# A change to a kernel

A Trainium2 kernel in raw Bass. Each change is traced through the code before it is run; then its result is given, and at the end why.

## The inputs

From the reference program:

~~~python
D_MODEL = 1024
BATCH = 1
SEQ = 256
DEPTH = 2
N_MIXERS = 2
N_META = 16
D_FF = 2816
CONV_WIDTH = 3
HEAD_DIM = 64
V_DIM = 2 * HEAD_DIM
N_HEADS = D_MODEL // (2 * HEAD_DIM)
ROT_DIM = HEAD_DIM // 4
ROPE_THETA = 500000.0
Q_BLOCK = 128
FRONT_PAD = Q_BLOCK - N_META
N_CONV_LAYERS = (DEPTH + N_MIXERS - 1) // N_MIXERS
N_ATTN_LAYERS = DEPTH // N_MIXERS
NORM_EPS = 1e-6
SUBLN_EPS = 1e-5
NEG_INF = -1e30
DEPTH_2 = 1
HEAD_DIM_2 = 128
DSA_HEADS = 4
MOBA_HEADS = 4
IDX_HEADS = 8
IDX_DIM = 64
DSA_TOPK_MAX = 256
MOBA_BLOCK = 256
MOBA_TOPK = 3
D_FF_2 = -(-8 * D_MODEL // 768) * 256
ROPE_THETA_2 = 10000.0
EPS = 1e-6
NEG = -1e30
DSA_Q_BLOCK = 128
MOBA_Q_BLOCK = 32
DSA_W = DSA_HEADS * HEAD_DIM_2
MOBA_W = MOBA_HEADS * HEAD_DIM_2
IN_SIZES = (DSA_W, DSA_W, DSA_W, IDX_HEADS * IDX_DIM, IDX_DIM, IDX_HEADS,
            MOBA_W, MOBA_W, MOBA_W, D_MODEL, D_MODEL)
IN_W = sum(IN_SIZES)
N_MOD = 6
_drawn_inputs = setup_inputs
def setup_inputs(seed=0):
    out = dict(first_inputs(seed))
    for name, value in second_inputs(seed + 1).items():
        if name != "x":
            out[name + "_2"] = value
    return out
def setup_inputs(seed=0):
    import zlib
    import numpy as np
    out = dict(_drawn_inputs(seed))
    spreads = {}
    factors = {'attn_subln_g': 4.648,
     'ln_ffn2': 3.121,
     'b_mod_2': 3.16,
     'g_mix_norm_2': 8.0,
     'g_ffn_norm_2': 6.875,
     'g_q_dsa_2': 8.0,
     'g_k_dsa_2': 8.0,
     'g_q_moba_2': 8.0,
     'g_k_moba_2': 8.0}
    for name, (base, spread) in spreads.items():
        noise = np.random.default_rng([zlib.crc32(name.encode()), seed]).standard_normal(out[name].shape)
        drawn = base * np.exp(spread * noise) if base else spread * noise
        out[name] = __import__('jax').numpy.asarray(drawn.astype(out[name].dtype))
    for name, factor in factors.items():
        out[name] = (out[name] * factor).astype(out[name].dtype)
    return out
~~~

## The kernel

This version passes the check below. Parts that the changes do not touch are left out, as marked.

~~~python
import math
from contextlib import ExitStack
import numpy as np
import concourse.bass as bass
from concourse import mybir
F32, F32R, BF16 = mybir.dt.float32, mybir.dt.float32r, mybir.dt.bfloat16
ACT = mybir.ActivationFunctionType
ALU = mybir.AluOpType
AX = mybir.AxisListType
P = 128
D = 1024
KT = D // P
SEQ, META = 256, 16
TOK = SEQ + META
FF = 2816
FT = FF // P
UNIT = 2048
RING = 4
GROUP = 4
# ... lines 20 to 24 left out
TOPK = min(256, SEQ // 4)
IDX_SCALE = (IDX_HEADS ** -0.5) * (64 ** -0.5)
MOD_UNITS = 24
MOD_PARTS = 4
MOD_PER = MOD_UNITS // MOD_PARTS
COPIED = 5
WARM = 20
H_PARTS = ((0, 2), (2, 4), (4, 8))
PITCH = 320
# ... lines 34 to 37 left out
V_GFFN = V_GMIX + 8
V_GQK = V_GFFN + 8
# ... lines 40 to 42 left out
V_ALL = V_LAM + 4
# ... lines 44 to 50 left out
        self.name, self.units, self.tiles, self.T = name, units, tiles, tokens
        self.cols = SEQ + 2 if name == "gate_up" and plan["u"] > N_SHIFTED else tokens
        self.u0, self.t0 = plan["u"], plan["t"]
        self.tail = tail
# ... lines 55 to 59 left out
        self.shift = plan["shift"]
# ... lines 61 to 86 left out
    def evicted(self, t):
        return t - self.e_shift
# ... lines 89 to 92 left out
    def bank(self, t):
        first = 2 * GROUP if self.name == "w_in" else GROUP
        return (t - self.t0) % 4 if self.quad and t >= self.t0 + first else (t + self.shift) % 8
def build(nc, w_units, mod_units, x_in, vectors, constants, tables2, out):
    ctx = ExitStack()
    with ctx:
# ... lines 99 to 103 left out
        stages = {}
# ... lines 105 to 128 left out
        assert n_units % RING == 0
        S0, I0, E0, A0, X0 = {}, {}, {}, {}, {}
        silus = given = events = a_tiles = x_tiles = 0
# ... lines 132 to 138 stand in the diff
        used_by = plan["used"]
        H_UP4 = 6 * KT
        a_bytes = FT * PITCH * 4
# ... lines 142 to 160 left out
        KB = 1024
# ... lines 162 to 167 left out
        qi = at("qi", 28 * KB, [P, 4, SEQ])
        gates = at("gates", 32 * KB, [P, 16, SEQ])
# ... lines 170 to 174 left out
        tab = at("tab", 56 * KB, [P, 4, SEQ])
# ... lines 176 to 180 left out
        w_hi = sb("w_hi", [P, RING, UNIT], F32R)
        w_lo = sb("w_lo", [P, RING, UNIT], F32R)
        h = sb("h", [P, KT, TOK])
        mod = sb("mod", [P, 48])
# ... lines 185 to 187 left out
        x_hi = nc.alloc_sbuf_tensor_at("x_hi", [P, KT, PITCH], F32R, offset=x_at)
        x_lo = nc.alloc_sbuf_tensor_at("x_lo", [P, KT, PITCH], F32R, offset=x_at + x_bytes)
# ... lines 190 to 192 left out
        pair_a = sb("pair_a", [P, 2, TOK])
        pair_b = sb("pair_b", [P, 2, TOK])
# ... lines 195 to 202 left out
        rstd = norm_part("rstd", 12 * TOK + 64, [P, TOK])
        ki = norm_part("ki", 0, [P, SEQ])
        wi_T = norm_part("wi_T", KB, [P, SEQ])
# ... lines 206 to 208 left out
        vec = sb("vec", [P, V_ALL])
        g_out = sb("g_out", [P, 49])
        gain2 = sb("gain2", [P, 16])
# ... lines 212 to 215 left out
        small = sb("small", [P, 4, 8])
# ... lines 217 to 226 left out
        ps = ctx.enter_context(nc.psum_tensor("ps", [P, 8, 512], F32))
        raw_loaded = [sem(f"raw_loaded{i}") for i in range(RING)]
# ... lines 229 to 231 left out
        mask_loaded, tables_loaded, rope1_loaded = sem("mask_loaded"), sem("tables_loaded"), sem("rope1_loaded")
        mod_loaded, out_stored = [sem(f"mod_loaded{i}") for i in range(2)], sem("out_stored")
        S = {n: sem(n) for n in (
# ... lines 235 to 241 stand in the diff
            "scored", "max_ready", "probs_ready", "weights_ready", "p_turned", "pT_ready", "pv_done", "o_evicted",
            "rows_done", "row_sums", "row_scaled", "row_products", "row_roped", "rows_turned", "rows_stored",
            "tab_scaled", "tab_turned", "tab_stored",
            "idx_scored", "idx_relu", "idx_used", "sel_ready", "gate_ready",
            "vec_chain")}
        class Count:
            def __init__(self):
                self.n = {}
            def up(self, name, k=1):
                self.n[name] = self.n.get(name, 0) + k
                return self.n[name]
            def now(self, name):
                return self.n.get(name, 0)
        QK_GROUP, V_GROUP = (0, 2, 3, 5), (1, 4)
        ROW_BANKS = ((0, 1), (2, 3))
        ROW_V, ROW_QK = (0, 3), (1, 2, 4, 5)
        ROW_GAIN, ROW_ROOTS = (2, 3, 0, 1), (0, 1, 3, 4)
# ... lines 259 to 269 stand in the diff
            sp.dma_start(vec[:, :], vectors).then_inc(vectors_loaded, 16)
# ... lines 271 to 324 left out
        def _(pe):
            c = Count()
            def three_pass(dst, slot, col, hi, lo, start, stop):
                wh, wl = w_hi[:, slot, col:col + P], w_lo[:, slot, col:col + P]
                pe.matmul(dst, wh, hi, start=start, stop=False)
                pe.matmul(dst, wh, lo, start=False, stop=False)
                return pe.matmul(dst, wl, hi, start=False, stop=stop)
            def hi_passes(dst, slot, col, hi):
                pe.matmul(dst, w_hi[:, slot, col:col + P], hi, start=True, stop=False)
                pe.matmul(dst, w_lo[:, slot, col:col + P], hi, start=False, stop=False)
# ... lines 335 to 345 left out
                pe.wait_ge(S["tile_evicted"], n + shift)
# ... lines 347 to 392 left out
                                ins.then_inc(S["tile_done"], 1)
# ... lines 394 to 414 left out
                                ins.then_inc(S["tile_done"], 1)
# ... lines 416 to 448 left out
                            ins.then_inc(S["tile_done"], 1)
# ... lines 450 to 453 left out
            def row_sums(T, bank):
                pe.wait_ge(S["sumsq_ready"], c.up("sumsq_ready"))
                pe.matmul(ps[:, bank, 0:T], ones, sq_sum[:, 0:T], start=True, stop=True).then_inc(S["stats_done"], 1)
                c.up("sq_ready", KT)
                c.up("std_ready")
# ... lines 459 to 478 left out
            def stats(st, nx, evict=True, filler=8):
                if evict:
                    pe.wait_ge(S["f_ready"], c.up("f_ready", COPIED))
                column_sums_split(nx.T, st.bank(st.t0))
                keep_busy(st, 5)
                spread(nx.T, spread_bank(nx))
                keep_busy(st, filler)
            def mod_sums(part, bank, columns):
                pe.wait_ge(S["mod_used"], MOD_PER * (part + 1))
                for n in columns:
                    ins = pe.matmul(ps[:, bank, 288 + n:289 + n], mod_acc[part][:, n // 2, (n % 2) * P:(n % 2) * P + P],
                                    ones[:, 0:1], start=True, stop=True)
                if columns[-1] == 2 * MOD_PER - 1:
                    ins.then_inc(S["mod_psum"], 1)
# ... lines 493 to 538 left out
                        ins.then_inc(S["tile_done"], 1)
# ... lines 540 to 601 left out
                pe.wait_ge(S["tile_evicted"], qkv.evicted(qkv.t0 + GROUP * (V_GROUP[g] + 1)))
# ... lines 603 to 613 left out
                pe.wait_ge(S["tile_evicted"], qkv.evicted(qkv.t0 + GROUP * QK_GROUP[g] + (2 if g > 0 and m < 2 else 4)))
# ... lines 615 to 711 left out
                pe.wait_ge(S["tile_evicted"], attn_out.evicted(attn_out.t0))
# ... lines 713 to 738 left out
                    ins.then_inc(S["tile_done"], 1)
# ... lines 740 to 774 left out
            stats(attn_out, stages["up", 3])
# ... lines 776 to 805 stand in the diff
                ins.then_inc(S["rotated"], 1)
                ki_rotated.append(c.up("rotated"))
            ki_rotated = []
            def rotate(matrix, src, r):
                bank7_free()
# ... lines 811 to 817 stand in the diff
                n = P * (qt + 1)
# ... lines 819 to 821 left out
                for b, i in enumerate(heads):
                    rows = slice(64 * (i % 2), 64 * (i % 2) + 64)
                    col = b // 2 * n
# ... lines 825 to 827 left out
            def turn_tab(n):
                bank7_free()
                pe.wait_ge(S["tab_scaled"], n + 1)
                for comp in range(2):
                    for qt in range(2):
                        at_col = (2 * comp + qt) * P
                        ins = pe.transpose(ps[:, 7, at_col:at_col + P], gates[:, 2 * n + comp, qt * P:(qt + 1) * P], ident)
                ins.then_inc(S["tab_turned"], 1)
                c.up("tab_turned")
            def turn_rows(n, qt):
                bank7_free()
                pe.wait_ge(S["row_roped"], 2 * n + qt + 1)
                for m in range(HEADS2):
                    ins = pe.transpose(ps[:, 7, m * P:(m + 1) * P], row_out[:, qt, m, :], ident)
                ins.then_inc(S["rows_turned"], 1)
                c.up("rows_turned")
            def rows(j, between):
                for half in range(2):
# ... lines 846 to 855 stand in the diff
                        elif k == 0 and j == 1 and qt == 0:
                            pe.wait_ge(S["mod_evicted"], MOD_PARTS)
                        elif k == 0 and j == 1:
# ... lines 859 to 861 left out
                        dst = ps[:, ROW_BANKS[j % 2][qt], :]
# ... lines 863 to 906 left out
            def turn_p2(s):
                n = s % 2 + 1
                pe.wait_ge(S["weights_ready"], c.up("weights_ready"))
                pe.wait_ge(S["pT_ready"], c.now("p_turned"))
                for comp in range(2):
                    for kt in range(n):
                        col = (comp * n + kt) * P
                        ins = pe.transpose(ps[:, 6, col:col + P], pair_b[:, comp, kt * P:(kt + 1) * P], ident)
                ins.then_inc(S["p_turned"], 1)
                c.up("p_turned")
            def values2(s):
                which, pair, n = s // 4, s // 2 % 2, s % 2 + 1
# ... lines 919 to 922 left out
                for comp in range(2):
                    for kt in range(n):
                        ins = pe.matmul(ps[:, 7, comp * P:comp * P + P], v[:, kt, 2 * pair + comp, :],
# ... lines 926 to 939 stand in the diff
                2: [lambda: scores2(1), lambda: turn_p2(0)], 3: [lambda: values2(0)],
                4: [lambda: scores2(2), lambda: turn_p2(1)], 5: [lambda: values2(1)],
                6: [lambda: scores2(3), lambda: turn_p2(2)], 7: [lambda: values2(2)]})
            rows(5, {
                0: [lambda: turn_p2(3)], 2: [lambda: values2(3)],
                3: [lambda: turn_rows(2, 0)], 4: [lambda: turn_rows(2, 1)]})
# ... lines 946 to 958 stand in the diff
            bank7_free()
# ... lines 960 to 965 left out
        def _(dve):
            c = Count()
            nxt = [0]
            def chain(ins):
                ins.then_inc(S["vec_chain"], 1)
# ... lines 971 to 976 left out
            def split_to(u_end):
                while nxt[0] < min(u_end, n_units):
                    if quarters[0]:
                        low_piece(4 - quarters[0])
                    else:
                        low_part(nxt[0])
                        nxt[0] += 1
            def low_piece(n):
                u, first = nxt[0], quarters[0]
                quarters[0] = (first + n) % 4
                cols = slice(first * UNIT // 4, (first + n) * UNIT // 4)
                if first == 0:
                    dve.wait_ge(S["hi_ready"], u + 1)
                ins = dve.tensor_tensor(w_lo[:, u % RING, cols], raw[:, u % RING, cols],
                                        w_hi[:, u % RING, cols].bitcast(F32), ALU.subtract)
                if first + n == 4:
                    ins.then_inc(S["lo_ready"], 1)
                    nxt[0] += 1
            def low_half():
                low_piece(2 if quarters[0] % 2 == 0 else 1)
            def bcast(row, T, n=2):
                return row[:, 0:T].unsqueeze(1).broadcast_to([P, n, T])
# ... lines 999 to 1006 left out
                dve.wait_ge(S["tile_done"], t + 2 + 8 * i)
                dve.tensor_tensor(gate, ps[:, b:b + 2, 0:C], bcast(rstd, C), ALU.mult).then_inc(S["tile_evicted"], 2)
                dve.wait_ge(S["tile_done"], t + 4 + 8 * i)
                dve.tensor_tensor(up, ps[:, b + 2:b + 4, 0:C], bcast(rstd, C), ALU.mult).then_inc(S["tile_evicted"], 2)
                dve.wait_ge(S["tile_evicted"], st.evicted(t + 4) + 8 * i)
# ... lines 1012 to 1061 left out
            def mod_evict(part, bank):
                cols = slice(2 * MOD_PER * part, 2 * MOD_PER * (part + 1))
                dve.wait_ge(S["mod_psum"], part + 1)
                dve.tensor_tensor(mod[:, cols], ps[:, bank, 288:288 + 2 * MOD_PER],
                                  vec[:, V_BMOD + 2 * MOD_PER * part:V_BMOD + 2 * MOD_PER * (part + 1)],
                                  ALU.add).then_inc(S["mod_evicted"], 1)
# ... lines 1068 to 1073 left out
            def add_square(m, T, last=7):
                if m == 0 or m > last:
                    return
                dve.wait_ge(S["sq_ready"], c.now("sq_ready") + m + 1)
                first = sq[:, 0, 0:T] if m == 1 else sq_sum[:, 0:T]
                if m > 1:
                    dve.wait_ge(S["sq_used"], c.now("sq_used") + m - 1)
                dve.tensor_tensor(sq_sum[:, 0:T], first, sq[:, m % 2, 0:T], ALU.add)\
                   .then_inc(S["sq_used" if m < last else "sumsq_ready"], 1)
            def squares_done(last=7):
                c.up("sq_ready", 8)
                c.up("sq_used", last - 1)
            def root(T, between=None):
                n = 2 if T == 2 * P else 3
                dve.wait_ge(S["std_ready"], c.up("std_ready"))
                dve.reciprocal(r_col[:, 0:n], std_col[:, 0:n]).then_inc(S["rstd_columns"], 1)
                if between is not None:
# ... lines 1091 to 1100 stand in the diff
                if normed:
                    for m in range(8):
                        add_square(m, T, last=6)
                        if m < COPIED:
                            dve.wait_ge(S["sq_ready"], c.now("sq_ready") + m + 1)
                            dve.tensor_copy(f[:, m, 0:T], ps[:, st.bank(st.t0 + m), 0:T]).then_inc(S["f_ready"], 1)
                    squares_done(last=6)
                    c.up("f_ready", COPIED)
# ... lines 1109 to 1126 stand in the diff
                        if m >= 2:
                            dve.wait_ge(S["h_ready"], n_h + m - 1)
                        if m >= COPIED:
                            dve.wait_ge(S["f_kept"], c.up("f_kept"))
                        dve.tensor_tensor(pair_a[:, m % 2, 0:T], f[:, m, 0:T], spread[:, 0:T], ALU.mult)\
# ... lines 1132 to 1138 stand in the diff
                            dve.wait_ge(S["vec_chain"], n_v + m + 1)
                        else:
                            scaled = ps[:, src.bank(src.t0 + m), 0:T]
                            dve.wait_ge(S["tile_done"], src.t0 + m + 1)
# ... lines 1143 to 1149 stand in the diff
                           .then_inc(S["x_ready"], 1)
                    if between is not None and m in between:
                        between[m]()
                if update:
# ... lines 1154 to 1179 stand in the diff
                if nx.cols > nx.T:
                    dve.memset(rstd[:, nx.T:nx.cols], 1.0)
                dve.reciprocal(rstd[:, 0:nx.T], rstd[:, 0:nx.T]).then_inc(S["rstd_kept"], 1)
# ... lines 1183 to 1186 left out
                dve.wait_ge(S["rstd_kept"], c.up("rstd_kept"))
# ... lines 1188 to 1265 left out
                        dve.wait_ge(S["tile_done"], t + 2 + 2 * q)
                        dve.tensor_tensor(dst[:, :, :], ps[:, b + 2 * q:b + 2 * q + 2, 0:TOK], bcast(rstd, TOK),
                                          ALU.mult).then_inc(S["tile_evicted"], 2)
                    dve.wait_ge(S["tile_evicted"], conv.evicted(t + 4))
# ... lines 1270 to 1287 left out
                        dve.wait_ge(S["tile_done"], t + 2 + 2 * q)
# ... lines 1289 to 1291 left out
                                          ALU.mult).then_inc(S["tile_evicted"], 2)
                        dve.wait_ge(S["tile_evicted"], conv.evicted(t + 2 + 2 * q))
# ... lines 1294 to 1318 left out
                    dve.wait_ge(S["tile_done"], t + m + 2)
# ... lines 1320 to 1323 left out
                    ins.then_inc(S["tile_evicted"], 2)
                dve.wait_ge(S["tile_evicted"], st.evicted(t + 2 * pairs[-1] + 2))
# ... lines 1326 to 1360 left out
                dve.tensor_tensor(x, x, cos1, ALU.mult).then_inc(S["vec_chain"], 1)
# ... lines 1362 to 1473 left out
            gate_up(3, mod_work)
# ... lines 1475 to 1481 stand in the diff
                if r is None:
                    swapped = ps[:, 3, 0:SEQ]
                else:
                    x, dst = x[:, 2 * r:2 * r + 2, :], dst[:, 2 * r:2 * r + 2, :]
# ... lines 1486 to 1493 left out
                dve.tensor_tensor(x, x, cos, ALU.mult).then_inc(S["vec_chain"], 1)
# ... lines 1495 to 1498 left out
            def idx_add(r):
# ... lines 1500 to 1502 left out
                src = (work1, work2)[r % 2][:, :, :].rearrange("p a n -> p (a n)")
# ... lines 1504 to 1512 left out
            def take_best(qt, times):
                x = score[:, qt, 0:P * (qt + 1)]
                for _ in range(times):
                    chain(dve.max(top8[:, :], x))
                    chain(dve.match_replace(x, top8[:, :], x, TAKEN))
            def select(qt):
                n = P * (qt + 1)
                x = score[:, qt, 0:n]
# ... lines 1521 to 1530 stand in the diff
                dst = q_col[:, n // 2, :] if n % 2 == 0 else head_col[:, 8 + first:8 + end]
                dve.reciprocal(dst, head_col[:, first:end]).then_inc(S["head_columns"], 1)
            def row_rope(n, qt):
                if n % 2 == 0:
                    j = ROW_QK[n]
                    src = ps[:, ROW_BANKS[j % 2][qt], :].rearrange("p (a n) -> p a n", a=HEADS2)
                    dve.wait_ge(S["row_sums"], 2 * n + qt + 1)
                else:
                    src = row_k[:, qt, :, :]
# ... lines 1540 to 1543 left out
                straight, crossed, dst = row_parts[:, 0, :, :], row_parts[:, 1, :, :], row_out[:, qt, :, :]
                cos, sin = (bcast(row_tab[:, n, comp, qt, :], P, HEADS2) for comp in range(2))
                dve.tensor_tensor(straight, src, cos, ALU.mult).then_inc(S["vec_chain"], 1)
# ... lines 1547 to 1551 left out
                half = P // 2
# ... lines 1553 to 1558 left out
            def normalise(s):
                n = P * (s % 2 + 1)
                col = factors()
                dve.wait_ge(S["p_turned"], c.now("p_turned"))
                for comp in range(2):
                    ins = dve.tensor_scalar(pair_b[:, comp, 0:n], pair_a[:, comp, 0:n], col[:, 6 + comp:7 + comp],
                                            None, ALU.mult)
                ins.then_inc(S["weights_ready"], 1)
# ... lines 1567 to 1585 stand in the diff
            low_half()
            idx_add(0)
            low_half()
# ... lines 1589 to 1604 stand in the diff
            row_roots(1, 1)
# ... lines 1606 to 1675 left out
                dve.wait_ge(S["tile_done"], t + 2)
                dve.tensor_tensor(gates[:, m:m + 2, :], ps[:, dsa.bank(t):dsa.bank(t) + 2, 0:SEQ], gates[:, m:m + 2, :],
                                  ALU.mult).then_inc(S["tile_evicted"], 2)
# ... lines 1679 to 1683 left out
                    dve.wait_ge(S["tile_done"], t + 2)
                    dve.tensor_tensor(gates[:, 8 + m:10 + m, :], ps[:, moba.bank(t):moba.bank(t) + 2, 0:SEQ], gates[:, 8 + m:10 + m, :],
                                      ALU.mult).then_inc(S["tile_evicted"], 2)
                if 1 <= n < 5:
                    m = 2 * (n - 1)
                    dve.wait_ge(S["tile_evicted"], moba.evicted(moba.t0 + m + 2))
# ... lines 1690 to 1704 left out
                dve.wait_ge(S["tile_done"], last.t0 + m + 1)
# ... lines 1706 to 1708 left out
        def _(act):
# ... lines 1710 to 1715 left out
                    act.wait_ge(S[name], n + (8 if name == "tile_done" else 2) * i)
# ... lines 1717 to 1729 left out
            def split_to(u_end):
                while nxt[0] < min(u_end, n_units):
                    high_part(nxt[0])
                    nxt[0] += 1
# ... lines 1734 to 1736 left out
                act.wait_ge(S["tile_evicted"], st.evicted(t + 2) + 8 * i)
# ... lines 1738 to 1762 left out
            def square(m, src, T):
                if m >= 2:
                    act.wait_ge(S["sq_used"], c.now("sq_used") + max(1, m - 2))
                act.activation(sq[:, m % 2, 0:T], src, ACT.Square).then_inc(S["sq_ready"], 1)
            def table(func):
                act.activation(eps[:, 2:3], eps[:, 0:1], func)
            def wide_root(T, bank):
                act.wait_ge(S["stats_done"], c.up("stats_done"))
                act.activation(rstd[:, 0:T], ps[:, bank, 0:T], ACT.Sqrt, bias=eps[:, 0:1], scale=1.0 / D)\
                   .then_inc(S["std_ready"], 1)
            def root(T, bank):
                act.wait_ge(S["stats_done"], c.up("stats_done"))
# ... lines 1775 to 1781 stand in the diff
                table(ACT.Sqrt)
                if normed:
                    for m in range(8):
                        act.wait_ge(S["tile_done"], st.t0 + m + 1)
# ... lines 1786 to 1788 left out
                    c.up("sq_used", 5)
# ... lines 1790 to 1811 stand in the diff
                split_to(nx.u0 + 5)
# ... lines 1813 to 1916 left out
            def split():
                split_to(nxt[0] + 1)
# ... lines 1919 to 1991 left out
            subln_hi(3)
# ... lines 1993 to 1999 stand in the diff
                for m in range(HEADS2):
                    ins = act.activation(f[:, m, qt * P:(qt + 1) * P], ps[:, ROW_BANKS[j % 2][qt], m * P:(m + 1) * P], ACT.Square,
                                         accum_out=row_sum[:, 4 * qt + m:4 * qt + m + 1])
                ins.then_inc(S["row_sums"], 1)
            def row_std(n, qt=None):
                cols = slice(0, 8) if qt is None else slice(4 * qt, 4 * qt + 4)
                act.wait_ge(S["row_sums"], 2 * n + (2 if qt is None else qt + 1))
                act.wait_ge(S["head_columns"], 3 + ROW_ROOTS[n] + (qt or 0))
                bias, scale = (eps[:, 3:4], 1.0) if n % 2 == 0 else (eps[:, 0:1], 1.0 / P)
                act.activation(head_col[:, cols], row_sum[:, cols], ACT.Sqrt, bias=bias, scale=scale)\
                   .then_inc(S["head_std"], 1)
            def row_scale(n, qt):
# ... lines 2012 to 2015 left out
                for m in range(HEADS2):
                    ins = act.activation(row_k[:, qt, m, :], ps[:, ROW_BANKS[j % 2][qt], m * P:(m + 1) * P], ACT.Identity,
                                         scale=head_col[:, 8 + 4 * qt + m:9 + 4 * qt + m])
# ... lines 2019 to 2024 left out
            def store_tab(n):
                act.wait_ge(S["tab_turned"], n + 1)
                act.activation(row_tab[:, n, :, :, :], ps[:, 7, :].rearrange("p (a b n) -> p a b n", a=2, b=2),
                               ACT.Copy).then_inc(S["tab_stored"], 1)
            def relu(r):
                act.wait_ge(S["idx_scored"], r + 1)
                if r == 2:
                    act.wait_ge(S["idx_used"], 1)
                dst = (work1, work2)[r % 2][:, :, :].rearrange("p (b a) n -> p b (a n)", b=2)
                act.activation(dst, ps[:, 4:6, :], ACT.Relu).then_inc(S["idx_relu"], 1)
# ... lines 2035 to 2053 left out
                   .then_inc(S["o_evicted"], 1)
            def branch_hi(which):
# ... lines 2056 to 2078 stand in the diff
            store_rows(0, 1)
            row_squares(1, 0)
# ... lines 2081 to 2143 left out
                act.wait_ge(S["tile_evicted"], w_in.evicted(w_in.t0 + GROUP * (k + 3)))
# ... lines 2145 to 2180 left out
        half = dim // 2
# ... lines 2182 to 2219 left out
    small = np.concatenate([key, key, w[:, 2112:2120], np.zeros((D, 120), np.float32)], axis=1)
# ... lines 2221 to 2253 left out
~~~

## The check

Each version is built for the chip and then run in the instruction-level simulator with its race detector on. The run must end, and the outputs must be finite and agree with the reference within bounds. A version can fail by a data race, a semaphore race, a deadlock, NaN or inf, wrong values, a read of memory that it has not written, or a refusal by the build. The simulator fills memory that was never written with NaN and refuses most reads of bytes that still belong to an earlier tile.

## Change 1, to the kernel above

~~~diff
--- before.py
+++ after.py
@@ -132,7 +132,7 @@
         for key, n_silu, n_event, n_tiles, x in (
                 (("up", 0), 11, 11, FT, 8), ("conv_in", 0, 4, 8, 8), (("up", 1), 11, 11, FT, 8),
                 (("up", 2), 11, 11, FT, 8), ("qkv", 0, 4, 8, 8), (("up", 3), 11, 11, FT, 8),
-                ("w_in", 0, 2, 8, 8), ("br", 0, 4, 8, 0), (("up", 4), 11, 11, FT, 8)):
+                ("w_in", 0, 2, 8, 16), ("br", 0, 4, 8, 0), (("up", 4), 11, 11, FT, 8)):
             S0[key], I0[key], E0[key], A0[key], X0[key] = silus, given, events, a_tiles, x_tiles
             given += n_event if key != "w_in" else 0
             silus, events, a_tiles, x_tiles = silus + n_silu, events + n_event, a_tiles + n_tiles, x_tiles + x
@@ -235,7 +235,7 @@
             "hi_ready", "lo_ready", "hi_piece", "lo_piece", "eps_ready", "lam_product", "warm_ready", "warmed", "weights_used", "tile_done", "tile_evicted",
             "x_hi_ready", "x_ready", "shift_ready", "act_in_ready", "a_hi_ready", "a_ready", "silu_done",
             "sq_ready", "sq_used", "sumsq_ready", "stats_done", "std_ready", "rstd_columns", "rstd_spread", "rstd_kept", "f_ready", "f_kept",
-            "h_ready", "full_ready", "head_columns", "head_spread",
+            "h_ready", "full_ready", "full_kept", "entry_ready", "head_columns", "head_spread",
             "silu_c_ready", "mod_first", "mod_used", "mod_psum", "mod_evicted", "lam_in", "lam_sums", "lam_exp",
             "turned", "v_stored", "rotated", "rotation_read", "normed_heads", "roped", "qk_ready",
             "head_sq", "head_sums", "head_std",
@@ -259,11 +259,11 @@
         def end_of(st):
             return st.u0 + st.units
         def side_bank(st):
-            return (st.t0 + st.shift + 7) % 8
+            return 3 if st.name == "w_in" else (st.t0 + st.shift + 7) % 8
         def mod_bank(st):
             return (st.t0 + st.shift + 6) % 8
         def spread_bank(st):
-            return (st.t0 + st.shift + COPIED - 1) % 8
+            return 2 if st.name == "w_in" else (st.t0 + st.shift + COPIED - 1) % 8
         block = ctx.enter_context(nc.Block())
         @block.sync
         def _(sp):
@@ -776,30 +776,51 @@
             gate_up(3, X0["up", 3])
             k_outer(stages["down", 3], a_of[SEQ], A0["up", 3])
             w_in = stages["w_in"]
-            stats(stages["down", 3], w_in, filler=60)
-            stats(stages["down", 3], w_in, evict=False, filler=10)
-            def small_group():
-                u = w_in.u0
-                pe.wait_ge(S["lo_ready"], u + 1)
+            stats(stages["down", 3], w_in)
+            def entry_groups():
+                u, C = w_in.u0, SEQ + 2
+                def small(k, m):
+                    return ps[:, m, 0:C], u % RING, (k * 2 + m) * P
+                def query(k, m):
+                    return ps[:, GROUP + m, 0:C], (u + 1 + k // 4) % RING, (k % 4 * GROUP + m) * P
+                pe.wait_ge(S["lo_ready"], u + 2)
+                pe.wait_ge(S["x_hi_ready"], X0["w_in"] + 1)
+                for m in range(2):
+                    hi_passes(*small(0, m), x_hi[:, 0, 0:C])
+                for m in range(GROUP):
+                    hi_passes(*query(0, m), x_hi[:, 0, 0:C])
                 for k in range(KT):
+                    if k == 4:
+                        pe.wait_ge(S["lo_ready"], u + 3)
                     pe.wait_ge(S["x_ready"], X0["w_in"] + k + 1)
-                    for m in range(2):
-                        if k == 0:
-                            wait_bank(w_in, w_in.t0 + m)
-                        ins = three_pass(ps[:, m, 0:SEQ], u % RING, (k * 2 + m) * P, x_hi[:, k, 0:SEQ],
-                                         x_lo[:, k, 0:SEQ], k == 0, k == KT - 1)
-                        if k == KT - 1:
-                            ins.then_inc(S["tile_done"], 2)
-                    if 1 <= k < 7:
-                        mod_sums(3, 2, range(2 * k - 2, 2 * k))
+                    if k == 0:
+                        for dst, slot, col in [small(0, m) for m in range(2)] + [query(0, m) for m in range(GROUP)]:
+                            pe.matmul(dst, w_hi[:, slot, col:col + P], x_lo[:, 0, 0:C], start=False, stop=False)
+                    else:
+                        for m in range(2):
+                            ins = three_pass(*small(k, m), x_hi[:, k, 0:C], x_lo[:, k, 0:C], False, k == KT - 1)
+                            if k == KT - 1:
+                                ins.then_inc(S["tile_done"], 2)
+                        for m in range(GROUP):
+                            ins = three_pass(*query(k, m), x_hi[:, k, 0:C], x_lo[:, k, 0:C], False, k == KT - 1)
+                            if k == KT - 1:
+                                ins.then_inc(S["tile_done"], 1)
+                        if k == 3:
+                            ins.then_inc(S["weights_used"], 1)
+                    if 1 <= k < 5:
+                        mod_sums(3, side_bank(w_in), range(3 * k - 3, 3 * k))
+                    if k == 5:
+                        row_sums(SEQ, side_bank(w_in))
             def bank7_free():
+                pe.wait_ge(S["tile_evicted"], w_in.evicted(w_in.t0 + 2 * GROUP))
                 for name, n in (("v_stored", c.now("turned")), ("rotation_read", c.now("rotated")),
                                 ("head_std", c.now("head_sums")), ("tab_stored", c.now("tab_turned")),
                                 ("rows_stored", c.now("rows_turned")), ("o_evicted", c.now("pv_done"))):
                     if n:
                         pe.wait_ge(S[name], n)
             def key_and_weights():
-                pe.wait_ge(S["tile_evicted"], w_in.evicted(w_in.t0 + GROUP))
+                pe.wait_ge(S["mod_evicted"], MOD_PARTS)
+                pe.wait_ge(S["entry_ready"], 1)
                 pe.matmul(ps[:, 3, 0:SEQ], rot_i, ki[:, :], start=True, stop=True)
                 for qt in range(2):
                     ins = pe.transpose(ps[:, 3, SEQ + qt * P:SEQ + (qt + 1) * P], wi_T[:, qt * P:(qt + 1) * P], ident)
@@ -811,7 +832,7 @@
                 pe.matmul(ps[:, 7, :], matrix, src[:, 2 * r:2 * r + 2, :], start=True, stop=True).then_inc(S["rotated"], 1)
                 c.up("rotated")
             def rotate_qi(r):
-                pe.wait_ge(S["tile_evicted"], w_in.evicted(w_in.t0 + GROUP * 2))
+                pe.wait_ge(S["entry_ready"], 2)
                 rotate(rot_i, qi, r)
             def idx_scores(r):
                 qt, heads = ((0, range(8)), (1, range(4)), (1, range(4, 8)))[r]
@@ -846,10 +867,12 @@
                     u = w_in.u0 + FIRST_ROW + 2 * j + half
                     pe.wait_ge(S["lo_ready"], u + 1)
                     order = [(kk, qt) for kk in range(4) for qt in range(2)]
-                    if half == 1:
+                    if half == 1 and j > 0:
                         order = [(kk, qt) for qt in range(2) for kk in range(4)]
                     for n, (kk, qt) in enumerate(order):
                         k = 4 * half + kk
+                        if j == 0 and qt == 0:
+                            pe.wait_ge(S["x_ready"], X0["w_in"] + KT + k + 1)
                         wh, wl = (w[:, u % RING, 4 * P * kk:4 * P * (kk + 1)] for w in (w_hi, w_lo))
                         if k == 0 and j == 0:
                             pe.wait_ge(S["tile_evicted"], w_in.evicted(w_in.t0 + GROUP))
@@ -926,14 +949,14 @@
                                         pT2[:, comp * n + kt, :], start=kt == 0, stop=kt == n - 1)
                 ins.then_inc(S["pv_done"], 1)
                 c.up("pv_done")
-            small_group()
+            entry_groups()
             xs = (x_hi, x_lo)
-            group(w_in, 0, xs, between={1: [lambda: key_and_weights()]})
-            rows(0, {
-                0: [lambda: rotate_qi(0)], 1: [lambda: rotate_qi(1)], 2: [lambda: turn_tab(0)],
-                3: [lambda: idx_scores(0)], 4: [lambda: turn_tab(1)], 6: [lambda: idx_scores(1)]})
-            rows(1, {0: [lambda: turn_tab(2)], 1: [lambda: turn_tab(3)], 2: [lambda: idx_scores(2)]})
-            rows(2, {2: [lambda: turn_rows(0, 0)], 4: [lambda: turn_rows(0, 1)]})
+            rows(0, {7: [lambda: key_and_weights()]})
+            rows(1, {
+                0: [lambda: turn_tab(0)], 1: [lambda: rotate_qi(0)], 2: [lambda: rotate_qi(1)],
+                3: [lambda: turn_tab(1)], 4: [lambda: idx_scores(0)], 5: [lambda: turn_tab(2)],
+                6: [lambda: idx_scores(1)], 7: [lambda: turn_tab(3)]})
+            rows(2, {1: [lambda: idx_scores(2)], 4: [lambda: turn_rows(0, 0)], 6: [lambda: turn_rows(0, 1)]})
             rows(3, {2: [lambda: turn_rows(1, 0)], 5: [lambda: turn_rows(1, 1)]})
             rows(4, {
                 0: [lambda: scores2(0)],
@@ -946,13 +969,13 @@
             first_gates({2: [lambda: turn_rows(3, 0)]})
             paired(w_in, 7, xs, between={5: [lambda: turn_rows(3, 1)]}, halves=(1,))
             paired(w_in, 8, xs, between={
-                3: [lambda: scores2(4)],
-                5: [lambda: scores2(5), lambda: turn_p2(4)], 6: [lambda: values2(4)],
-                7: [lambda: scores2(6), lambda: turn_p2(5)]})
+                5: [lambda: scores2(4)],
+                7: [lambda: scores2(5), lambda: turn_p2(4)]})
             paired(w_in, 9, xs, between={
-                0: [lambda: values2(5)],
-                1: [lambda: scores2(7), lambda: turn_p2(6)], 2: [lambda: values2(6)],
-                4: [lambda: turn_p2(7)], 5: [lambda: values2(7)]})
+                0: [lambda: values2(4)],
+                1: [lambda: scores2(6), lambda: turn_p2(5)], 2: [lambda: values2(5)],
+                3: [lambda: scores2(7), lambda: turn_p2(6)], 4: [lambda: values2(6)],
+                6: [lambda: turn_p2(7)], 7: [lambda: values2(7)]})
             paired(w_in, 10, xs)
             pe.wait_ge(S["probs_ready"], 2 * c.now("scored"))
             pe.wait_ge(S["pT_ready"], c.now("p_turned"))
@@ -1091,10 +1114,10 @@
                     between()
                 dve.wait_ge(S["rstd_spread"], c.up("rstd_spread"))
             def shift_columns(shift):
-                dve.wait_ge(S["shift_ready"], 1)
+                dve.wait_ge(S["shift_ready"], c.up("shift_ready"))
                 dve.tensor_tensor(x_lo[:, :, SEQ:SEQ + 2], shift.unsqueeze(2).broadcast_to([P, KT, 2]),
                                   x_hi[:, :, SEQ:SEQ + 2].bitcast(F32), ALU.subtract)
-            def tail(st, gain, nx, next_gain, shift=None, normed=True):
+            def tail(st, gain, nx, next_gain, normed=True):
                 T = st.T
                 off = TOK - T
                 split_to(nx.u0 + (1 if st is stages["attn_out"] else 2))
@@ -1109,18 +1132,20 @@
                     low_piece(1)
                     dve.wait_ge(S["f_ready"], c.now("f_ready"))
                     root(T, between=lambda: low_piece(1))
-                pieces = {2: lambda: low_piece(1), 4: lambda: low_piece(1)} if st is stages["attn_out"] else None
-                update_and_prepare(T, off, gain, next_gain, shift, normed, nx, spread=ps[:, spread_bank(nx), :],
+                pieces = None
+                if st is stages["attn_out"]:
+                    pieces = {2: lambda: low_piece(1), 4: lambda: low_piece(1)}
+                elif st is stages["down", 3]:
+                    pieces = {m: lambda: low_piece(1) for m in (2, 4, 7, 8, 9)}
+                update_and_prepare(T, off, gain, next_gain, normed, nx, spread=ps[:, spread_bank(nx), :],
                                    src=None if normed else st, between=pieces)
             def second_gains(w):
                 gains = gain2[:, 8 * w:8 * w + 8]
                 chain(dve.tensor_scalar(gains, mod[:, 8 + 24 * w:16 + 24 * w], 1.0, None, ALU.add))
                 chain(dve.tensor_tensor(gains, gains, vec[:, V_GMIX + 8 * w:V_GMIX + 8 * w + 8], ALU.mult))
-            def update_and_prepare(T, off, gain, next_gain, shift, normed, nx, update=True, spread=None, src=None, between=None):
+            def update_and_prepare(T, off, gain, next_gain, normed, nx, update=True, spread=None, src=None, between=None):
                 n_h = c.now("h_ready")
                 n_v = c.now("vec_chain")
-                deferred = shift is None
-                last = 7 if deferred else 6
                 hi, lo = x_hi, x_lo
                 for m in range(8 + 2):
                     if update and m < 8 and normed:
@@ -1132,7 +1157,7 @@
                            .then_inc(S["vec_chain"], 1)
                         c.up("vec_chain")
                     if m >= 2 and nx is not None:
-                        add_square(m - 2, T, last)
+                        add_square(m - 2, T)
                     if update and m < 8:
                         if normed:
                             scaled = pair_a[:, m % 2, 0:T]
@@ -1143,7 +1168,7 @@
                         dve.scalar_tensor_tensor(h[:, m, off:off + T], scaled, gain[:, m:m + 1], h[:, m, off:off + T],
                                                  ALU.mult, ALU.add).then_inc(S["h_ready"], 1)
                     k = m - 1
-                    if 0 <= k < 8 and deferred:
+                    if 0 <= k < 8:
                         dve.wait_ge(S["x_hi_ready"], c.up("x_hi_ready"))
                         dve.scalar_tensor_tensor(lo[:, k, 0:T], h[:, k, off:off + T], next_gain[:, k:k + 1],
                                                  hi[:, k, 0:T].bitcast(F32), ALU.mult, ALU.subtract)\
@@ -1154,26 +1179,7 @@
                     c.up("h_ready", 8)
                 if nx is None:
                     return
-                squares_done(last)
-                if deferred:
-                    return
-                low_piece(1)
-                root(T, between=lambda: low_piece(1))
-                for m in range(8 + 2):
-                    if m < 8:
-                        dve.tensor_tensor(f[:, m, 0:T], h[:, m, off:off + T], spread[:, 0:T], ALU.mult)\
-                           .then_inc(S["vec_chain"], 1)
-                        c.up("vec_chain")
-                    k = m - 1
-                    if 0 <= k < 8:
-                        dve.wait_ge(S["vec_chain"], c.now("vec_chain") - (1 if m < 8 else 0))
-                        dve.tensor_scalar(f[:, k, 0:T], f[:, k, 0:T], next_gain[:, k:k + 1], shift[:, k:k + 1],
-                                          ALU.mult, ALU.add).then_inc(S["full_ready"], 1)
-                    k = m - 2
-                    if k >= 0:
-                        dve.wait_ge(S["x_hi_ready"], c.up("x_hi_ready"))
-                        dve.tensor_tensor(lo[:, k, 0:T], f[:, k, 0:T], hi[:, k, 0:T].bitcast(F32),
-                                          ALU.subtract).then_inc(S["x_ready"], 1)
+                squares_done()
             def before_evictions(nx, part=None):
                 split_to(nx.u0 + (3 if nx is stages["up", 3] else 4))
                 dve.wait_ge(S["std_ready"], c.up("std_ready"))
@@ -1475,7 +1481,8 @@
             down(3, mod_work)
             w_in = stages["w_in"]
             second_gains(0)
-            tail(stages["down", 3], g_out[:, 24:32], w_in, gain2[:, 0:8], shift=mod[:, 0:8])
+            shift_columns(mod[:, 0:8])
+            tail(stages["down", 3], g_out[:, 24:32], w_in, gain2[:, 0:8])
             def rotation(dst, which, x, r=None):
                 cos, sin = tab[:, 2 * which, :], tab[:, 2 * which + 1, :]
                 dve.wait_ge(S["rotated"], c.up("rotated"))
@@ -1521,10 +1528,6 @@
                 chain(dve.tensor_scalar(x, x, TAKEN / 2, NEG, ALU.is_gt, ALU.mult))
                 dve.tensor_tensor(sel[:, qt, 0:n], x, mask[:, META + P - P * qt:META + P - P * qt + n],
                                   ALU.add).then_inc(S["sel_ready"], 1)
-            def scale_tables():
-                for n in range(4):
-                    dve.tensor_scalar(gates[:, 2 * n:2 * n + 2, :], tab[:, 0:2, :], vec[:, V_GQK + ROW_GAIN[n]:V_GQK + ROW_GAIN[n] + 1],
-                                      None, ALU.mult).then_inc(S["tab_scaled"], 1)
             def row_roots(n, qt=None):
                 first, end = (0, 8) if qt is None else (4 * qt, 4 * qt + 4)
                 dve.wait_ge(S["head_std"], c.up("head_std"))
@@ -1567,19 +1570,62 @@
                 c.up("p_turned")
             def store(g, dst, pairs=(0, 1)):
                 evict4(w_in, g, dst[:, :, :], SEQ, False, pairs)
-            u0 = w_in.u0
+            def entry_root():
+                dve.wait_ge(S["std_ready"], c.up("std_ready"))
+                dve.memset(rstd[:, SEQ:SEQ + 2], 1.0)
+                dve.reciprocal(rstd[:, 0:SEQ], rstd[:, 0:SEQ]).then_inc(S["rstd_kept"], 1)
+                dve.wait_ge(S["rstd_kept"], c.up("rstd_kept"))
+            def entry_evict(pair, t, bank, k):
+                dve.wait_ge(S["tile_done"], t + k)
+                dve.tensor_tensor(pair[:, :, 0:SEQ + 2], ps[:, bank:bank + 2, 0:SEQ + 2], bcast(rstd, SEQ + 2),
+                                  ALU.mult).then_inc(S["tile_evicted"], k)
+            def with_shift(dst, pair, j):
+                return dve.tensor_scalar(dst, pair[:, j, 0:SEQ], pair[:, j, SEQ:SEQ + 1], None, ALU.add)
+            def full(m):
+                dve.tensor_tensor(f[:, m, 0:SEQ], h[:, m, META:TOK], rstd[:, 0:SEQ], ALU.mult).then_inc(S["full_ready"], 1)
+            def full_lo(m):
+                dve.wait_ge(S["x_hi_ready"], c.up("x_hi_ready"))
+                dve.tensor_tensor(x_lo[:, m, 0:SEQ], f[:, m, 0:SEQ], x_hi[:, m, 0:SEQ].bitcast(F32),
+                                  ALU.subtract).then_inc(S["x_ready"], 1)
+            u0, t0 = w_in.u0, w_in.t0
             split_to(u0 + 4)
-            mod_evict(3, 2)
-            dve.wait_ge(S["tile_done"], w_in.t0 + 4)
-            dve.tensor_copy(ki[:, :], ps[:, 0, 0:SEQ])
-            dve.tensor_copy(wi_T[:, :], ps[:, 1, 0:SEQ]).then_inc(S["tile_evicted"], 4)
-            dve.wait_ge(S["tile_evicted"], w_in.evicted(w_in.t0 + 4))
-            split_to(u0 + 5)
+            entry_root()
+            entry_evict(pair_a, t0, 0, 4)
+            full(0)
+            full(1)
+            full(2)
+            full_lo(0)
+            full(3)
+            full_lo(1)
+            low_half()
+            full(4)
+            full_lo(2)
+            low_half()
+            full(5)
+            full_lo(3)
+            full(6)
+            full_lo(4)
+            full(7)
+            full_lo(5)
+            full_lo(6)
+            full_lo(7)
+            mod_evict(3, side_bank(w_in))
+            dve.wait_ge(S["tile_evicted"], w_in.evicted(t0 + 4))
+            with_shift(ki[:, :], pair_a, 0)
+            with_shift(wi_T[:, :], pair_a, 1).then_inc(S["entry_ready"], 1)
+            entry_evict(pair_b, t0 + 4, 4, 2)
+            dve.wait_ge(S["entry_ready"], 1)
+            entry_evict(pair_a, t0 + 6, 6, 2)
+            split_to(u0 + 6)
             dve.wait_ge(tables_loaded, 16)
             rotation(work1[:, 0, :], 1, ki[:, :])
-            scale_tables()
-            split_to(u0 + 6)
-            store(0, qi)
+            dve.wait_ge(S["tile_evicted"], w_in.evicted(t0 + 8))
+            for j in range(2):
+                with_shift(qi[:, j, :], pair_b, j)
+            for j in range(2):
+                ins = with_shift(qi[:, 2 + j, :], pair_a, j)
+            ins.then_inc(S["entry_ready"], 1)
+            low_half()
             rotation(work1, 1, qi, 0)
             low_half()
             rotation(work1, 1, qi, 1)
@@ -1589,16 +1635,14 @@
             low_half()
             idx_add(1)
             low_half()
-            low_half()
             idx_add(2)
-            take_best(0, TOPK // 8 - 3)
+            low_half()
             row_rope(0, 0)
             low_half()
             row_rope(0, 1)
-            low_half()
             row_roots(0)
             low_half()
-            take_best(0, 3)
+            take_best(0, TOPK // 8)
             low_half()
             row_roots(1, 0)
             row_rope(1, 0)
@@ -1775,7 +1819,7 @@
                 n = 2 if T == 2 * P else 3
                 act.activation(std_col[:, 0:n], ps[:, bank:bank + n, 0], ACT.Sqrt, bias=eps[:, 0:1], scale=1.0 / D)\
                    .then_inc(S["std_ready"], 1)
-            def tail(st, nx, next_gain, full=False, normed=True):
+            def tail(st, nx, next_gain, normed=True):
                 T = st.T
                 off = TOK - T
                 split_to(nx.u0 + (1 if st is stages["attn_out"] else 2))
@@ -1790,22 +1834,17 @@
                     root(T, st.bank(st.t0))
                     for m in range(COPIED, 8):
                         act.activation(f[:, m, 0:T], ps[:, st.bank(st.t0 + m), 0:T], ACT.Copy).then_inc(S["f_kept"], 1)
-                prepare(T, off, next_gain, full, st.bank(st.t0), pieces=(2, 3, 4, 5) if st is stages["attn_out"] else ())
-            def prepare(T, off, next_gain, full, bank, hi=x_hi, pieces=()):
+                prepare(T, off, next_gain, st.bank(st.t0),
+                        pieces=(2, 3, 4, 5) if st in (stages["attn_out"], stages["down", 3]) else ())
+            def prepare(T, off, next_gain, bank, hi=x_hi, pieces=()):
                 for m in range(8):
                     act.wait_ge(S["h_ready"], c.up("h_ready"))
-                    if not full:
-                        act.activation(hi[:, m, 0:T], h[:, m, off:off + T], ACT.Identity,
-                                       scale=next_gain[:, m:m + 1]).then_inc(S["x_hi_ready"], 1)
+                    act.activation(hi[:, m, 0:T], h[:, m, off:off + T], ACT.Identity,
+                                   scale=next_gain[:, m:m + 1]).then_inc(S["x_hi_ready"], 1)
                     square(m, h[:, m, off:off + T], T)
                     if m in pieces:
                         high_piece()
-                c.up("sq_used", 5 if full else 6)
-                if full:
-                    root(T, bank)
-                    for m in range(8):
-                        act.wait_ge(S["full_ready"], c.up("full_ready"))
-                        act.activation(hi[:, m, 0:T], f[:, m, 0:T], ACT.Copy).then_inc(S["x_hi_ready"], 1)
+                c.up("sq_used", 6)
             def before_evictions(nx, bank):
                 split_to(nx.u0 + (4 if nx is stages["up", 3] else 5))
                 wide_root(nx.T, bank)
@@ -1993,7 +2032,10 @@
             tail(stages["attn_out"], up3, ln(1, 4))
             before_evictions(up3, side_bank(up3))
             gate_up(3)
-            tail(stages["down", 3], w_in, None, full=True)
+            act.wait_ge(S["mod_evicted"], 1)
+            act.activation(x_hi[:, :, SEQ:SEQ + 2], mod[:, 0:8].unsqueeze(2).broadcast_to([P, KT, 2]), ACT.Copy)\
+               .then_inc(S["shift_ready"], 1)
+            tail(stages["down", 3], w_in, gain2[:, 0:8])
             def row_squares(n, qt):
                 j = ROW_QK[n]
                 act.wait_ge(S["rows_done"], 2 * j + qt + 1)
@@ -2056,23 +2098,45 @@
                 heads = slice(4 * which, 4 * which + 4)
                 act.wait_ge(S["o_evicted"], 16 + 8 - 4 * which)
                 act.activation(o2_hi[:, heads, :], f[:, heads, 0:SEQ], ACT.Copy).then_inc(S["a_hi_ready"], 1)
+            def scale_tables():
+                act.wait_ge(tables_loaded, 16)
+                for n in range(4):
+                    act.activation(gates[:, 2 * n:2 * n + 2, :], tab[:, 0:2, :], ACT.Identity,
+                                   scale=vec[:, V_GQK + ROW_GAIN[n]:V_GQK + ROW_GAIN[n] + 1]).then_inc(S["tab_scaled"], 1)
+            def whole(m):
+                act.wait_ge(S["full_ready"], m + 1)
+                act.activation(f[:, m, 0:SEQ], f[:, m, 0:SEQ], ACT.Identity, scale=gain2[:, m:m + 1],
+                               bias=mod[:, m:m + 1]).then_inc(S["full_kept"], 1)
+            def whole_hi(m):
+                act.wait_ge(S["full_kept"], m + 1)
+                act.activation(x_hi[:, m, 0:SEQ], f[:, m, 0:SEQ], ACT.Copy).then_inc(S["x_hi_ready"], 1)
+            scale_tables()
+            wide_root(SEQ, side_bank(w_in))
+            split_to(w_in.u0 + 5)
+            act.wait_ge(S["tile_done"], w_in.t0 + 2 * GROUP)
+            for m in range(KT + 1):
+                if m < KT:
+                    whole(m)
+                if m >= 1:
+                    whole_hi(m - 1)
             split_to(w_in.u0 + 6)
             split()
-            store_tab(0)
-            relu(0)
-            store_tab(1)
-            split()
-            relu(1)
             store_v2(0)
             store_v2(1)
+            store_tab(0)
+            split()
+            store_tab(1)
+            relu(0)
             store_tab(2)
+            relu(1)
+            split()
             store_tab(3)
-            split()
-            relu(2)
             split()
             row_squares(0, 0)
             row_squares(0, 1)
+            relu(2)
             row_std(0)
+            split()
             split()
             store_rows(0, 0)
             split()
~~~

### Trace

**1. The diff, hunk by hunk.**
- `X0` step of `w_in` goes from 8 to 16.
- New semaphores `full_kept` and `entry_ready`.
- `side_bank(w_in)` becomes 3 and `spread_bank(w_in)` becomes 2.
- PE: `entry_groups` replaces `small_group` and query group 0. It uses banks 0, 1, 4-7 and 3. `bank7_free`, `key_and_weights` and `rotate_qi` get other waits.
- PE `rows`: per-k `x_ready` waits at j == 0, and another order. The `between` schedules move, also in `paired` 8 and 9.
- DVE: `shift_columns` counts, and `tail` loses its `shift` branch and gains low pieces. The entry sequence uses `rstd`, `pair_a`, `pair_b`, `f`, `x_lo`, `ki`, `wi_T` and `qi`. `scale_tables` leaves, and low halves move.
- ACT: `prepare` always writes `x_hi`, and shift columns are added. `scale_tables`, `whole` and `whole_hi` are new, and splits and relus move.

**2. Arithmetic of the folded entry.** `x_hi[:, m, 0:256]` is now `h * gain2`, and columns 256:258 hold `mod[:, 0:8]`. After `psum * rstd`, with `rstd[:, 256:258]` set to 1, column 256 is W·shift. `with_shift` adds `pair[:, j, SEQ:SEQ + 1]`, a [P,1] fp32 pointer scalar in SBUF, which is legal. The later x is `f = h * rstd`, then `scale=gain2, bias=mod`, the same value as the removed path. C = 258 fits a 512-column bank and the 272 columns of `pair_a`.

**3. PSUM start flags.** At k = 0, `hi_passes` gives start=True in each of banks 0, 1, 4-7. The x_lo pass and every k ≥ 1 use start=False. Each group has its own bank, so no clearing meets another group. In bank 3, `mod_sums` takes columns 0-2, 3-5, 6-8, 9-11 at k = 1..4. Column 11 raises `mod_psum`. `row_sums` at k = 5 starts in the same bank; start clears bits and not data, so 288:300 stay.

**4. Are the entry banks free, now that `wait_bank` is gone?** The PE waits `x_hi_ready >= X0 + 1`. ACT raises it after `root` and after its copies of banks m = 5..7, on a strict FIFO queue. Copies 0..4 are covered by `f_ready` in `stats`. The spread in bank 2 is not written again until `rows(1)`, which waits `mod_evicted`; DVE raises that after its last spread read. Closed.

**5. Bank 3 readers.** ACT `wide_root` reads after `stats_done`. DVE `mod_evict` follows `entry_root`, which waits `std_ready`. The PE rewrites bank 3 only after `mod_evicted` 4 and `entry_ready` 1. No two engines meet there.

**6. Counters of the norm.** DVE `squares_done()` adds 8 to `sq_ready` and 6 to `sq_used`; ACT adds 6. `row_sums` raises `sumsq_ready`, `sq_ready` by KT and `std_ready`; ACT and DVE each count the one `std_ready`. All agree.

**7. Does the new piece at m = 7 hang DVE?** DVE enters with `split_to(u0 + 2)`. Two quarters before the update and those at m = 2 and 4 finish unit u0+2. At m = 7 `low_piece` waits `hi_ready` u0+4. ACT's loop body in `tail` has lines left out. In the passing code DVE's quarter before the root already needs `hi_ready` u0+3 while ACT's `split_to` gives only u0+2 and `pieces` is `()`. So that hidden loop must supply one unit. With the four new pieces at 2, 3, 4, 5 ACT reaches u0+4 before m = 7. Closed by `if m in pieces`.

**8. x_hi and x_lo rewritten under the PE?** ACT waits `tile_done >= t0 + 8`: small gives 2 + 2, query gives 4. All entry matmuls are then complete. `full_lo(m)` waits `x_hi_ready`, which follows that wait. `rows(0)` waits `X0 + 8 + k + 1` at qt == 0 for each k; half 1 now runs kk-outer, so qt = 1 follows qt = 0. Closed.

**9. f.** `full(m)` raises `full_ready`. `whole(m)` waits m + 1 and raises `full_kept`. `whole_hi` waits that, and `full_lo` comes after `x_hi_ready`. `row_squares` overwrites `f` only after `rows_done`, hence after every `x_ready`.

**10. Shift columns.** ACT waits `mod_evicted` 1 and `mod[:, 0:12]` is part 0. DVE's first `c.up("shift_ready")` is 1 and a later call waits 2. The PE reads both column pairs after later increments of the same strict-FIFO engines.

**11. pair_a, ki, qi.** `entry_evict(pair_a, t0 + 6, ...)` waits `entry_ready` 1, raised after the reads. `ki` and `wi_T` fill the first 2 KiB of the norm area while `rstd` starts at 3328. `qi` is rotated only after `entry_ready` 2. Evictions total 4 + 2 + 2 = 8, matching `bank7_free`.

**12. Ring at the entry.** Unit u0 is read until k = 7, yet `weights_used` rises at k = 3. Could u0's slot go early? The removed `small_group` raised `tile_done` and no `weights_used`, so unit u0 is freed by `tile_done` and the increment belongs to u0+1. The plan itself is left out, but this agrees with it. ACT's `split_to(u0 + 5)` comes after `wide_root`, which needs only k = 5.

**13. Low halves against splits.** After `split_to(u0 + 6)` ten low halves follow up to `row_roots(1, 0)`, ten in the old text too. Half 3 needs hi u0+8, given after `store_tab(0)`. Half 5 needs u0+9, given after `relu(1)`, whose scores need only lo u0+7 from half 2. Half 7 needs u0+10, given before `row_squares`. No cycle.

**14. One split too many?** Through the split after `row_std(0)` ACT had 6+1+1+1+1+1 = 11; now it has 12, and 13 after `store_rows(0, 0)`. Unit u0+12 takes the slot of u0+8, free once `rows(2)` ends. `rows(2)` needs only `rows_stored` 1, raised before that split. So it holds here. `turn_rows(1, 0)` at k = 2 of `rows(3)` lies inside unit u0+9. A split before row 1's scaling would wait for that unit. Those lines are left out, so this is a risk and not a finding.

**15. scale_tables on ACT.** `gates` at 32-48 KB overlaps the activations of `down`; `tail` has waited for all its tiles. `tables_loaded` is waited on before `wide_root`; the DMA's own wait is left out. ACT here blocks `std_ready`, so a table load gated on a late w_in event would hang. No printed line gates it so.

**16. Later attention.** `scores2(4)` to `values2(7)` move later but keep their mutual order. The ACT and DVE partners are partly left out. Each `turn_p2` still follows the scores it uses.

**17. Weighing.** No printed line gives a race, wrong value or cycle. The remaining danger is a hang from the extra split or the moved scores. The riskiest new access is ACT's rewrite of `x_hi` under the PE, closed by `act.wait_ge(S["tile_done"], w_in.t0 + 2 * GROUP)`. The forecast is a pass.

Verdict before the run: it passes the check (chance of passing: 69 in 100).

### Result

The version passed the check. It also gave the right result on a Trainium2 chip.

## Why change 1 passed

A near version failed with a data race:

~~~text
RaceCondition: Single-core race (core 0)
WRITE(pair_a) without proper synchronization with prior op READ(pair_a) which is DVE instruction #1092, but this WRITE is only synchronized with DVE instructions through #1087.
Prior Instruction I-12098 : DVE TensorScalarPtr wait:S[tile_evicted]>=228 out=[dt.float32@ki_88_set:[[256, 128], [1, 256]]] in=[dt.float32@pair_a_set:[[544, 128], [1, 256]], dt.float32@pair_a_set+256:[[544, 128], [1, 1]]] op0=AluOpType.add reverse0=False op1=AluOpType.bypass reverse1=False apply_transpose=False is_tensor_scalar_addr=False is_scalar_tensor_tensor=False is_tensor_tensor_scan=False negate_second_output=False 
[cut]
~~~

From that version to this one:

~~~diff
--- before.py
+++ after.py
@@ -1615,4 +1615,5 @@
             with_shift(wi_T[:, :], pair_a, 1).then_inc(S["entry_ready"], 1)
             entry_evict(pair_b, t0 + 4, 4, 2)
+            dve.wait_ge(S["entry_ready"], 1)
             entry_evict(pair_a, t0 + 6, 6, 2)
             split_to(u0 + 6)
~~~

The easiest place to break was the second use of `pair_a`. `entry_evict(pair_a, t0, 0, 4)` fills it. The `with_shift` calls into `ki` and `wi_T` read it, and `entry_evict(pair_a, t0 + 6, 6, 2)` then overwrites it.

The evict itself waits only `tile_done`, a PE count, which says nothing of those DVE reads. `dve.wait_ge(S["entry_ready"], 1)` supplies the order, because `with_shift(wi_T[:, :], pair_a, 1)` raises `entry_ready` and stands behind the `ki` read in the same queue.

The near version lacks only that wait. Its message names a WRITE of `pair_a` against DVE instruction #1092, I-12098, which adds into `ki` from `pair_a`. The write was synchronised with DVE only through #1087. The write's own id is cut; it is likely the evict of `t0 + 6`.

The deciding rule comes from the message: the detector does not accept DVE program order for this write after read. The Trainium skill's VectorE page measures stale same-engine reads after writes, not this direction. Whether the near version would fail on a chip was not run. The later reuse of `x_hi` is closed by ACT's wait for `tile_done` at `w_in.t0 + 2 * GROUP`, since small gives 4 and query 4.

The trace in hindsight. The forecast was right. Step 11 decided it: it named the reuse of `pair_a` and quoted the `entry_ready` wait whose absence fails the near version. Step 17 ranked `x_hi` as riskiest, but step 11 had already covered the access that breaks.

No step's conclusion is false, but step 6 misstates one part: ACT does not count `std_ready`. ACT counts `stats_done` and raises `std_ready` in `wide_root`, and the PE and DVE count it. Recounted: ten low halves in both texts; splits 11 before, 12 now and 13 after `store_rows(0, 0)`; evictions 4 + 2 + 2 = 8; `rstd` at 12 * 272 + 64 = 3328.

Steps 7, 12, 14, 15 and 16 rested on left-out lines, and the unit numbers of steps 13 and 14 rest on the unprinted `FIRST_ROW`. The pass settles their open doubts about a hang: the extra ACT split, the moved scores and the `tables_loaded` wait.

To carry over. When a change reuses a staging buffer on the same VectorE queue, check that the second write waits, directly or through another engine, on a semaphore raised by the last read of the first contents or by a later VectorE compute instruction, or that an explicit drain stands between; a wait on the producer of the new data does not by itself order it.
